# A change to a kernel

A Trainium2 kernel in Tile. Each change is traced through the code before it is run; then its result is given, and at the end why.

## The inputs

From the reference program:

~~~python
D_MODEL = 1024
BATCH = 1
SEQ = 1024
DEPTH = 2
GRID_W = 64
CTX_LEN = 256
N_MIXERS = 2
D_FF = 4 * D_MODEL
NORM_EPS = 1e-6
LRU_WIDTH = D_MODEL
LRU_HEADS = 4
LRU_BLOCK = LRU_WIDTH // LRU_HEADS
LRU_CONV = 4
LRU_CONV_LEFT = 2
LRU_C = 8.0
N_DIRS = 2
HYENA_ORDER = 2
HYENA_CONV = 3
HYENA_CONV_LEFT = 1
FILTER_BANDS = 16
FILTER_EMB = 1 + 2 * FILTER_BANDS
FILTER_HIDDEN = 64
FILTER_TARGET = 1e-2
FAST_DECAY_PCT = 0.3
SLOW_DECAY_PCT = 1.5
kernel_name = 'hybrid_rglru_hyena_diffusion_block'
~~~

The reference program's inputs, by name, type and shape:

~~~text
x: float32 [1, 1024, 1024]
c: float32 [1, 1024]
ctx: float32 [1, 256, 1024]
c_ctx: float32 [1024]
ada_w: float32 [2, 1024, 6144]
ada_b: float32 [2, 6144]
norm_g: float32 [2, 2, 1024]
mlp_w1: float32 [2, 1024, 4096]
mlp_w2: float32 [2, 4096, 1024]
lru_w_in: float32 [1, 1024, 2048]
lru_b_in: float32 [1, 2048]
lru_conv_w: float32 [1, 4, 1024]
lru_conv_b: float32 [1, 1024]
lru_w_a: float32 [1, 2, 4, 256, 256]
lru_b_a: float32 [1, 2, 4, 256]
lru_w_i: float32 [1, 2, 4, 256, 256]
lru_b_i: float32 [1, 2, 4, 256]
lru_lambda: float32 [1, 2, 1024]
lru_w_out: float32 [1, 1024, 1024]
lru_b_out: float32 [1, 1024]
hy_w_in: float32 [1, 1024, 3072]
hy_b_in: float32 [1, 3072]
hy_conv_w: float32 [1, 3, 3072]
hy_conv_b: float32 [1, 3072]
hy_fw1: float32 [1, 33, 64]
hy_fb1: float32 [1, 64]
hy_fw2: float32 [1, 64, 64]
hy_fb2: float32 [1, 64]
hy_fw3: float32 [1, 64, 64]
hy_fb3: float32 [1, 64]
hy_fw4: float32 [1, 64, 4096]
hy_freq: float32 [1, 64]
hy_skip: float32 [1, 2, 1024]
hy_w_out: float32 [1, 1024, 1024]
hy_b_out: float32 [1, 1024]
final_g: float32 [1024]
~~~

## The kernel

This version passes the check below. Parts that the changes do not touch are left out, as marked.

~~~python
import math
from contextlib import ExitStack
import concourse.bass as bass
import concourse.tile as tile
from concourse import mybir
from concourse._compat import with_exitstack
from concourse.masks import make_identity
F32 = mybir.dt.float32
F32R = mybir.dt.float32r
AF = mybir.ActivationFunctionType
ALU = mybir.AluOpType
PSUM = bass.MemoryType.PSUM
DRAM = bass.MemoryType.DRAM
P = 128
D = 1024
T = 1024
TC = 256
NT = 8
# ... lines 19 to 30 left out
FORD = list(range(1, 9)) + [0] + list(range(9, 16))
# ... lines 32 to 34 left out
def tile_block(ctx: ExitStack, tc: tile.TileContext, a, out, dbg=None):
# ... lines 36 to 40 left out
    misc = ctx.enter_context(tc.tile_pool(name="misc", bufs=1))
# ... lines 42 to 45 left out
    def nm(s):
        uid[0] += 1
        return f"{s}_{uid[0]}"
    def psum():
        return psp.tile([P, 512], F32, tag="ps", name=nm("ps"))
    def psum_st():
        return psa.tile([P, 512], F32, tag="st", name=nm("pst"))
# ... lines 53 to 59 left out
    def vcols(name, i, n):
        o, w = _OFF[name]
        return vec[:, o + i:o + i + n]
    ident = misc.tile([P, P], F32, name="ident")
    make_identity(nc, ident)
    onesr = misc.tile([P, P], F32R, name="ones")
    nc.vector.tensor_scalar(onesr, ident, 0.0, 1.0, op0=ALU.mult, op1=ALU.add)
    ones = onesr.bitcast(F32)
# ... lines 68 to 72 left out
    lsplit = [None, None]
    wp_ = [None]
    def open_w():
        st = ExitStack()
        wp = st.enter_context(tc.tile_pool(name=nm("wp"), bufs=3, reuse_waits="tile"))
        def load(ap, eng=nc.sync):
            raw = wp.tile([P, 1024], F32, tag="raw", name=nm("raw"), bufs=2)
            eng.dma_start(raw, ap)
            hi = wp.tile([P, 1024], F32R, tag="hi", name=nm("whi"))
# ... lines 82 to 85 left out
        wp_[0] = wp
# ... lines 87 to 89 left out
    def pin(ins):
        if pinned[0]:
            if pinned[0] is not True:
                tc.add_manual_dep(ins.ins, pinned[0], NOSYNC, reason="order")
            pinned[0] = ins.ins.name
        return ins
    def mm3(ps, wh, wl, rh, rl, start, stop):
        first = pin(nc.tensor.matmul(ps, wh, rh, start=start, stop=False))
        pin(nc.tensor.matmul(ps, wh, rl, start=False, stop=False))
        pin(nc.tensor.matmul(ps, wl, rh, start=False, stop=stop))
        return first
    def gemm(ps, w, off, rh, rl, ks, kt):
        for k in ks:
            o = off + k * P
            ins = mm3(ps, w[0][:, o:o + P], w[1][:, o:o + P], rh[k], rl[k], k == 0, k == kt - 1)
        return ins
    def gemm2(pp, w, off, rh, rl, kt):
        for k in range(kt):
            o = off + k * P
            wh, wl = w[0][:, o:o + P], w[1][:, o:o + P]
            for x, y, first, last in ((wh, rh, k == 0, False), (wh, rl, False, False), (wl, rh, False, k == kt - 1)):
                for c in range(2):
                    nc.tensor.matmul(pp[c], x, y[c][k], start=first, stop=last)
    cond = misc.tile([P, 2, 8], F32, name="cond")
    nc.scalar.activation(cond.rearrange("p a k -> p (a k)"), vcols("c", 0, 16), AF.Silu)
    mod = misc.tile([P, 2, 6, 8], F32, name="mod")
# ... lines 116 to 137 stand in the diff
        return [lambda j=j, k=k: step(j, k) for j in range(2) for k in range(NT)]
    def ada_half(pool, l, j, h):
        acc = pool.tile([P, 512], F32, tag="acc", name=nm("acc"), bufs=1)
        for k in range(NT):
            w = pool.tile([P, 512], F32, tag="adaw", name=nm("adaw"), bufs=2)
            c0 = j * D + h * 512
            nc.sync.dma_start(w, a["ada_w"][l, k * P:(k + 1) * P, c0:c0 + 512])
            s = cond[:, 0, k:k + 1]
            if k == 0:
                nc.vector.tensor_scalar(acc, w, s, None, op0=ALU.mult)
            else:
                nc.vector.scalar_tensor_tensor(acc, w, s, acc, op0=ALU.mult, op1=ALU.add)
        ps = psum_st()
        for t in range(4):
            nc.tensor.matmul(ps[:, t:t + 1], acc[:, t * P:(t + 1) * P], ones[:, 0:1], start=True, stop=True)
        nc.vector.tensor_tensor(mod[:, l, j, 4 * h:4 * h + 4], ps[:, 0:4], vcols("ada_b", 48 * l + 8 * j + 4 * h, 4), op=ALU.add)
    def norm_stats(pool, xs, n, keep, aside=False):
        acc = pool.tile([P, 512], F32, tag="nacc", name=nm("nacc"), bufs=2)[:, :n]
        for k in range(NT):
            norm_add(pool, acc, xs(k), k, aside)
        return norm_rms(pool, acc, n, keep)
    def norm_add(pool, acc, x, k, aside=False):
        sq = acc if k == 0 else pool.tile([P, 512], F32, tag="nsq", name=nm("nsq"), bufs=2)[:, :acc.shape[-1]]
# ... lines 161 to 166 left out
    def norm_rms(pool, acc, n, keep, pin=lambda ins: ins):
        nb = n // P
        ps = psum_st()
        for t in range(nb):
            pin(nc.tensor.matmul(ps[:, t:t + 1], acc[:, t * P:(t + 1) * P], ones[:, 0:1], start=True, stop=True))
        ms = pool.tile([P, 4], F32, tag="nms", name=nm("nms"), bufs=2)
        nc.vector.tensor_scalar(ms[:, :nb], ps[:, :nb], 1.0 / D, EPS, op0=ALU.mult, op1=ALU.add)
# ... lines 174 to 179 left out
        nc.vector.scalar_tensor_tensor(r[:, :nb], q[:, :nb], 1.5, r[:, :nb], op0=ALU.add, op1=ALU.mult)
        return r
    def norm_bcast(pool, r, n, bufs=2, pin=lambda ins: ins):
        nb = n // P
        dg = [pool.tile([P, 512], F32R, tag=t, name=nm("ndg"), bufs=bufs) for t in ("nt", "nu")]
        for t in range(nb):
            ts_ = slice(t * P, (t + 1) * P)
            nc.scalar.activation(dg[0][:, ts_], ident, AF.Identity, scale=r[:, t:t + 1])
            nc.vector.scalar_tensor_tensor(dg[1][:, ts_], ident, r[:, t:t + 1], dg[0][:, ts_].bitcast(F32), op0=ALU.mult, op1=ALU.subtract)
        rb = psum_rb()
        for t in range(2):
# ... lines 191 to 197 stand in the diff
            x = xs(k)
# ... lines 199 to 206 stand in the diff
            r = norm_stats(pool, lambda k: xs[k], n, pool) if r is None else r
            norm_apply(pool, lambda k: xs[k], r, n, scale, shift, uh, ul)
    scl = misc.tile([P, 4, 8], F32, name="scl")
    sclc = misc.tile([P, 8], F32, name="sclc")
    def make_scale(dst, g, sc):
        nc.vector.scalar_tensor_tensor(dst, sc, 1.0, g, op0=ALU.add, op1=ALU.mult)
    rn = misc.tile([P, 2, 8], F32, name="rn")
    def split(pool, tag, src, shape, bufs, hi_eng=None):
        h_ = pool.tile(shape, F32R, tag=tag + "h", name=nm(tag + "h"), bufs=bufs)
        if hi_eng == "v":
            nc.vector.tensor_copy(h_, src)
        else:
            nc.scalar.copy(h_, src)
        l_ = pool.tile(shape, F32R, tag=tag + "l", name=nm(tag + "l"), bufs=bufs)
        nc.vector.tensor_tensor(l_, src, h_.bitcast(F32), op=ALU.subtract)
        return h_, l_
    def filter_pos(fp):
        pos = fp.tile([66, 512], F32, tag="pos", name="pos")
        nc.sync.dma_start(pos, a["pos"])
# ... lines 226 to 238 left out
            s = fp.tile([P, 512], F32, tag="fs", name=nm("fs"), bufs=2)
# ... lines 240 to 249 left out
    def filter_mat(fp, h):
        lo, up = h[0:64], h[64:128]
        hh = fp.tile([P, 1024], F32, tag="hh", name="hh")
        nc.sync.dma_start(hh[0:64, 512:1024], up)
        nc.sync.dma_start(hh[64:128, 0:511], lo[:, 1:512])
        nc.sync.dma_start(hh[64:128, 1023:1024], lo[:, 0:1])
        nc.scalar.copy(hh[0:64, 0:512], lo)
        nc.vector.tensor_copy(hh[64:128, 511:1023], up)
        hpr = fp.tile([P, 2048], F32R, tag="hp", name="hp")
        hp = hpr.bitcast(F32).rearrange("p (g j t) -> p g j t", g=16, j=4)
        nc.gpsimd.memset(hp, 0.0)
        for half in range(2):
            src = hh[64 * half:64 * half + 64]
            if half:
                src = src[:, ::-1]
            src = src.rearrange("p (t m j g) -> p g m j t", t=16, m=2, j=4, g=8)
            dst = hp.rearrange("p (g m) j t -> p g m j t", m=2)[64 * half:64 * half + 64]
            for m in range(2):
                for j in range(4):
                    eng = nc.scalar.copy if j % 2 else nc.vector.tensor_copy
                    eng(dst[:, :, m, j, 16 * half:16 * half + 16], src[:, :, m, j, :])
        hph = fp.tile([P, 2048], F32R, tag="hph", name="hph")
        for q in range(4):
            cs = slice(512 * q, 512 * q + 512)
            nc.scalar.copy(hph[:, cs], hpr[:, cs].bitcast(F32))
            nc.gpsimd.tensor_tensor(hpr[:, cs], hpr[:, cs].bitcast(F32), hph[:, cs].bitcast(F32), op=ALU.subtract)
        for n, t in enumerate((hph, hpr)):
            nc.sync.dma_start(hpd[:, :, n].rearrange("g p c -> p g c"), t.bitcast(F32).rearrange("p (g c) -> p g c", g=16))
    def filters(fp):
        LAG = 2
        st = {}
        steps = [(u, g) for u in (0, 2, 1, 3) for g in list(range(1, 16)) + [0]]
        mf = fp.tile([P, 2, P], F32, name="mf")
        nc.sync.dma_start(mf, a["mf"])
        tpos = fp.tile([P, 16], F32, name="tpos")
        nc.sync.dma_start(tpos, a["tpos"])
        def fetch(u):
            w = fp.tile([P, 2, 512], F32R, tag="w4", name=nm("w4"), bufs=2)
            raw = fp.tile([P, 512], F32, tag="fe", name=nm("w4r"), bufs=2)
# ... lines 289 to 296 left out
        def head(i):
# ... lines 298 to 301 left out
            if g == 1:
                if u in (0, 1):
                    st["decay"] = fp.tile([P, 512], F32, tag="decay", name=nm("decay"), bufs=1)
                    nc.sync.dma_start(st["decay"], a["decay"][:, u * 512:(u + 1) * 512])
                st["acc", u] = fp.tile([P, 512], F32, tag="facc", name=nm("facc"), bufs=2)
            if g == 8 and i + 9 < len(steps):
                fetch(steps[i + 9][0])
            hp, w4, acc = st["hp"], st["w4", u], st["acc", u]
# ... lines 310 to 323 left out
        def tail(i):
# ... lines 325 to 330 left out
            if g == 0:
                acc = st["acc", u]
# ... lines 333 to 351 left out
        return [[pool.tile([P, n], F32, tag=f"x{c}{k}", name=nm("xl"), bufs=1) for k in range(NT)] for c, n in ((0, 512), (1, 512), (2, TC))]
# ... lines 353 to 356 left out
    TOKENS = ("B00 U00 A00 X10 S00 Z01 U01 A01 X11 S01 "
# ... lines 358 to 360 left out
    def lru(load, open_x, npool, close_n):
        su = ExitStack()
        ups = [su.enter_context(tc.tile_pool(name=f"lu{c}", bufs=1, reuse_waits="tile")) for c in range(3)]
        up = su.enter_context(tc.tile_pool(name="lu", bufs=1, reuse_waits="tile"))
        def utile(s_, c, dt=F32R):
            return ups[c].tile([P, 512], dt, tag=f"u{s_}{c}", name=nm("u"), bufs=8)
        with ExitStack() as st:
            uh, ul = [None] * 3, [None] * 3
            for c in range(2):
                uh[c], ul[c] = ([utile(s_, c) for _ in range(NT)] for s_ in "hl")
            both = [utile("", 2) for _ in range(NT)]
            uh[2], ul[2] = [t[:, :TC] for t in both], [t[:, TC:] for t in both]
            xt = x_tiles(npool)
            with ExitStack() as fst:
                fs = fst.enter_context(tc.tile_pool(name="fs", bufs=1, reuse_waits="tile"))
                first = ada_first(fs, wp_[0])
                h = filter_pos(fs)
# ... lines 378 to 380 left out
                make_scale(scl[:, 0], vcols("norm_g", 0, 8), mod[:, 0, 1])
                make_scale(sclc, vcols("norm_g", 0, 8), modc[:, 1])
                w0 = [load(a["lru_w_in"][m]) for m in (8, 9, 0)]
                for c in (1, 2):
                    x_load(xt, c)
                with tc.high_priority():
# ... lines 387 to 393 stand in the diff
            lam = vcols("lru_lambda", 0, 16)
            nc.scalar.activation(sv[0], lam, AF.Abs)
            nc.scalar.activation(sv[0], sv[0], AF.Exp, scale=-1.0)
            nc.vector.tensor_scalar(sv[1], sv[0], 2.0, None, op0=ALU.add)
            nc.vector.reciprocal(sv[1], sv[1])
# ... lines 399 to 401 left out
            for q in (17, 15, 13, 11, 9, 7, 5, 3, 1):
                nc.vector.tensor_tensor(sv[3], sv[3], sv[2], op=ALU.mult)
                nc.vector.tensor_scalar(sv[3], sv[3], 1.0 / q, None, op0=ALU.add)
            nc.vector.tensor_tensor(sv[3], sv[3], sv[1], op=ALU.mult)
            nc.vector.tensor_scalar(sv[2], lam, -1.0, 0.0, op0=ALU.mult, op1=ALU.max)
            nc.vector.scalar_tensor_tensor(sv[3], sv[3], 2.0, sv[2], op0=ALU.mult, op1=ALU.add)
            nc.vector.tensor_scalar(sp8[:, 0], sv[3], 4.0, None, op0=ALU.mult)
            nc.vector.tensor_scalar(sp8[:, 1], sv[3], -8.0, None, op0=ALU.mult)
            lt = st.enter_context(tc.tile_pool(name="lt", bufs=1, reuse_waits="tile"))
            for tag, dt, w, n in (("hf", F32, T, 1), ("T", F32, T + TC, 2), ("xl2", F32R, T + TC, 1), ("I", F32, T + TC, 2), ("R", F32, T + TC, 2),
                                  ("z", F32, T + TC, 1), ("xc", F32, T + TC, 3), ("g", F32, T, 2)):
                lt.tile([P, w], dt, tag=tag, name=nm(tag), bufs=n)
            lx = st.enter_context(tc.tile_pool(name="lx", bufs=1, side="right", reuse_waits="tile"))
            def conv(eng, dst, z, dt, w):
                zv = z.rearrange("p (r w) -> p r w", w=w)
                ov = dst.rearrange("p (r w) -> p r w", w=w)
                nc.scalar.activation(dst, z, AF.Identity, scale=vcol("lru_conv_w", 16 + dt), bias=vcol("lru_conv_b", dt))
                for tap_, so, si in ((0, slice(2, w), slice(0, w - 2)), (1, slice(1, w), slice(0, w - 1)),
                                     (3, slice(0, w - 1), slice(1, w))):
# ... lines 421 to 437 stand in the diff
                x_ = lt.tile([P, T + TC], F32, tag="xc", name=nm("xc"), bufs=3)
                with tc.high_priority():
                    conv(nc.vector, x_[:, T:], z[:, T:], dt, TC)
                    conv(nc.vector, x_[:, :T], z[:, :T], dt, 64)
# ... lines 442 to 448 stand in the diff
                zz = [lt.tile([P, T + TC], F32, tag=t, name=nm("z"), bufs=n) for t, n in (("z", 1), ("xc", 3))]
                g = lt.tile([P, T], F32, tag="g", name=nm("g"), bufs=2)
                GT[0, 0] = g
                for c in range(3):
                    n = 3 if c < 2 else 2
                    pp = [psum() for _ in range(n)]
                    pp = [p if c < 2 else p[:, :TC] for p in pp]
                    for k in range(NT):
                        for i in range(n):
                            gemm(pp[i], w0[i], 0, uh[c], ul[c], [k], NT)
                    for i in range(2):
                        nc.scalar.activation(zz[i][:, cols[c]], pp[i], AF.Identity, bias=vcol("lru_b_in", 8 + i))
                    if c < 2:
# ... lines 462 to 477 stand in the diff
                ins = nc.scalar.activation(*args, **kw)
                if alast[0]:
                    tc.add_manual_dep(ins.ins, alast[0], NOSYNC, reason="order")
                alast[0] = ins.ins.name
            def U(h, m):
# ... lines 483 to 488 stand in the diff
                    for ai in range(2):
                        tag = ("R", "I")[ai] if dt < 7 else (("xc", "z"), ("xc", "xl2"))[e][ai]
                        r = lt.tile([P, T + TC], F32, tag=tag, name=nm("r"), bufs={"z": 1, "xl2": 1, "xc": 3}.get(tag, 2))
                        b = vcol(("lru_b_a", "lru_b_i")[ai], 8 * e + dt)
                        for c in range(3):
                            if c < 2:
                                p = psum()
                            else:
                                if pcx is None:
                                    pcx = psum()
                                p = pcx[:, ai * TC:(ai + 1) * TC]
                            xh = [XC[h, k][1][:, cols[c]] for k in range(2)]
                            xl = [XC[h, k][2][:, cols[c]] for k in range(2)]
# ... lines 502 to 508 stand in the diff
                dt = 2 * h + m
                rs_ = RW[h, m]
                ws = []
                for e in range(2):
                    W = lt.tile([P, T + TC], F32, tag="T", name=nm("T"), bufs=2)
                    table(W, rs_[e][0], AF.Tanh, scale=sp8[:, 0, 8 * e + dt:8 * e + dt + 1])
                    ws.append(W)
                for e in range(2):
                    table(rs_[e][0], rs_[e][0], AF.Exp, scale=sp8[:, 1, 8 * e + dt:8 * e + dt + 1])
                for e in range(2):
                    (R, I), W = rs_[e], ws[e]
# ... lines 520 to 526 stand in the diff
                dt = 2 * h + m
                rs_, ws = RW.pop((h, m))
                for e in range(2):
                    table(ws[e], ws[e], AF.Sqrt, scale=-1.0)
                (R, I), W = rs_[0], ws[0]
                nc.vector.tensor_tensor(I, I, W, op=ALU.mult)
                nc.vector.tensor_tensor_scan(W[:, T:], R[:, T:], I[:, T:], 0.0, op0=ALU.mult, op1=ALU.add)
                hf = lt.tile([P, T], F32, tag="hf", name=nm("hf"), bufs=1)
                nc.vector.tensor_tensor_scan(hf, R[:, :T], I[:, :T], W[:, T + TC - 1:T + TC], op0=ALU.mult, op1=ALU.add)
                (R, I), W = rs_[1], ws[1]
                (nc.gpsimd if dt < 6 else nc.vector).tensor_tensor(I, I, W, op=ALU.mult)
                nc.vector.tensor_tensor_scan(W[:, ::-1], R[:, ::-1], I[:, ::-1], 0.0, op0=ALU.mult, op1=ALU.add)
                (nc.gpsimd if dt < 6 else nc.vector).tensor_tensor(hf, hf, W[:, :T], op=ALU.add)
                tap("h", hf, dt)
                (nc.gpsimd if dt < 6 else nc.vector).tensor_tensor(hf, hf, GT[h, m], op=ALU.mult)
                tap("y0", hf, dt)
                (nc.sync if dt < 6 else nc.gpsimd).dma_start(yd[dt], hf)
            yh, yl = [[], []], [[], []]
            def Y(k, c):
                y = utile("", 2, F32)
                (nc.sync if k < 6 else nc.gpsimd).dma_start(y, yd[k][:, cols[c]])
                h_, l_ = utile("h", c), utile("l", c)
                nc.scalar.copy(h_, y)
# ... lines 550 to 585 stand in the diff
            for k in late:
                nc.sync.dma_start(xs[k], a["xT"][k * P:(k + 1) * P])
        if True:
            g1 = mod[:, 0, 2]
            gb = gate_bias(g1, "lru_b_out")
            with tc.high_priority():
                for k in late:
                    nc.scalar.activation(xs[k], xs[k], AF.Identity, bias=gb[:, k:k + 1])
            def upd(m, c, ps):
                x = xs[m][:, cols[c]]
                nc.vector.scalar_tensor_tensor(x, ps, g1[:, m:m + 1], x, op0=ALU.mult, op1=ALU.add)
            for m in late:
                w = load(a["lru_w_out"][m], eng=nc.gpsimd if late.index(m) >= 2 else nc.sync)
                if m == late[-1]:
                    ps = psum()
                    gemm(ps, w, 0, yh[0], yl[0], range(6), 6)
                    upd(m, 0, ps)
                    continue
                pp = [psum(), psum()]
                gemm2(pp, w, 0, yh, yl, 6)
                for c in range(2):
                    upd(m, c, pp[c])
# ... lines 608 to 612 left out
            acc = nrm[0].tile([P, 512], F32, tag="nacc", name=nm("nacc"), bufs=2)
# ... lines 614 to 634 left out
        nc.vector.tensor_tensor(gb, g1, vcols(bname, 0, 8), op=ALU.mult)
        return gb
    def in_gemm(load, wap, n, uh, ul, use, first=3):
        ws = [load(wap(m)) for m in range(first)]
        for c in range(2):
            for m in range(first):
                ps = psum()
                for k in range(NT):
                    i0 = gemm(ps, ws[m], 0, uh[c], ul[c], [k], NT)
                    if c == 0 and (m, k) >= (first - 1, 2):
                        tc.add_manual_dep(i0.ins, spread[0].ins.name, NOSYNC, reason="order")
                use(m, c, ps)
        for m in range(first, n):
            w = load(wap(m))
            pp = [psum(), psum()]
# ... lines 650 to 652 left out
    def mlp(load, l, xs, r0, ada_step, fin=None, normed=lambda: None, hook=lambda: None):
        with ExitStack() as st:
            uh, ul = [None, None], [None, None]
            for c in (1, 0):
                if c == 0:
                    hp = st.enter_context(tc.tile_pool(name=nm("mh"), bufs=1, reuse_waits="tile"))
                up = st.enter_context(tc.tile_pool(name=nm("mu"), bufs=8, reuse_waits="tile"))
                uh[c], ul[c] = ([up.tile([P, 512], F32R, tag=f"u{s_}{c}", name=nm("u")) for _ in range(NT)] for s_ in "hl")
# ... lines 661 to 664 left out
            for fb in range(8):
                hh = [[None] * 4, [None] * 4]
                hl = [[None] * 4, [None] * 4]
# ... lines 668 to 673 left out
                    l_ = hp.tile([P, 512], F32R, tag="hl", name=nm("hl"), bufs=8)
# ... lines 675 to 686 left out
                def w2(q, mm, rnd):
                    pp = [psum() for c in rnd]
# ... lines 689 to 691 left out
                ws = {}
# ... lines 693 to 724 left out
    def hyena(load, xs, close_x, close_w, reopen_x, reopen_w):
        vst, bst = ExitStack(), ExitStack()
        units = [(0, 0), (0, 1), (1, 0), (1, 1)]
        cp = [None]
        with ExitStack() as st2:
            uh, ul = [None, None], [None, None]
            for c in range(2):
                up = st2.enter_context(tc.tile_pool(name=nm("hu"), bufs=8, reuse_waits="tile"))
                uh[c], ul[c] = ([up.tile([P, 512], F32R, tag="u" + s_, name=nm("u")) for _ in range(NT)] for s_ in "hl")
            if True:
                for c in range(2):
                    norm_split(nrm[0], [x[:, c * 512:(c + 1) * 512] for x in xs], 512, scl[:, 2], mod[:, 1, 0], uh[c], ul[c])
            gb = gate_bias(mod[:, 1, 2], "hy_b_out")
            for k in range(NT):
# ... lines 739 to 742 left out
            bp = bst.enter_context(tc.tile_pool(name="hb", bufs=1, side="right", reuse_waits="tile"))
            m1 = bp.tile([P, 2, P], F32, name="m1")
            nc.sync.dma_start(m1, a["m1"])
            V, X1, BIG = [None, None], [None, None], {}
            def vtile():
                return vp.tile([P, 8, 512], F32, tag="v", name=nm("v"))
            def s1(u, g):
                o, c = units[u]
                if g == 0 and u != 1:
                    BIG[u] = (cp[0] if u % 2 else xb).tile([P, 16, 512], F32, tag="big", name=nm("big"), bufs=1)
                for m in range(2):
                    ps = psum()
                    pin(nc.tensor.matmul(ps, m1[:, m], V[c][:, g], start=True, stop=True))
# ... lines 756 to 762 stand in the diff
            nc.vector.tensor_copy(cw[:, 3], vcols("hy_conv_b", 0, 24))
            for k in range(4):
                for o in range(2):
                    nc.vector.tensor_tensor(cw[:, k, 8 * o:8 * o + 8], cw[:, k, 8 * o:8 * o + 8], rn[:, o], op=ALU.mult)
            zp = st2.enter_context(tc.tile_pool(name="hz", bufs=1, reuse_waits="tile"))
            zt = {}
            def row(m):
                return m if m < 8 else (m + 8 if m < 16 else m - 8)
            def use(m, c, ps):
                cs = slice(c * 512, (c + 1) * 512)
                z = zp.tile([P, 512], F32, tag="z", name=nm("z"), bufs=2)
                r = row(m)
                nc.scalar.activation(z, ps, AF.Identity, bias=vcol("hy_b_in", r))
# ... lines 776 to 780 left out
                nc.vector.tensor_scalar(zo[:, cs], z, cw[:, 1, r:r + 1], cw[:, 3, r:r + 1], op0=ALU.mult, op1=ALU.add)
                nc.vector.scalar_tensor_tensor(ov[:, :, 1:], zv[:, :, :63], cw[:, 0, r:r + 1], ov[:, :, 1:], op0=ALU.mult, op1=ALU.add)
                nc.vector.scalar_tensor_tensor(ov[:, :, :63], zv[:, :, 1:], cw[:, 2, r:r + 1], ov[:, :, :63], op0=ALU.mult, op1=ALU.add)
# ... lines 784 to 788 left out
            def finish(m):
# ... lines 790 to 803 left out
                for g4 in range(2):
                    pt = psum()
                    for gg in range(4):
                        nc.tensor.transpose(pt[:, gg * P:(gg + 1) * P], src[:, 4 * g4 + gg], ident)
                    nc.scalar.copy(dst[c][:, 4 * g4:4 * g4 + 4, o:o + P], pt.rearrange("p (g d) -> p g d", g=4))
            order = list(range(15)) + list(range(16, 24)) + [15]
            in_gemm(load, lambda i: a["hy_w_in"][row(order[i])], 24, uh, ul, lambda i, c, ps: use(order[i], c, ps))
            for m in fin[-3:]:
                finish(m)
        close_w()
        with ExitStack() as st:
# ... lines 815 to 847 stand in the diff
                if o == 0:
                    if g == 0:
                        V[c] = vtile()
                    nc.vector.tensor_tensor(V[c][:, g], po, X1[c][:, g], op=ALU.mult)
                else:
                    nc.scalar.copy(V[c][:, g], po)
# ... lines 854 to 873 stand in the diff
                nc.vector.tensor_tensor(t2[lo], ps[up], kk[lo], op=ALU.mult)
                nc.vector.scalar_tensor_tensor(t2[up], ps[lo], -1.0, kk[lo], op0=ALU.mult, op1=ALU.mult)
                if f == 0:
# ... lines 877 to 899 stand in the diff
                Y[ct // 4].append(t)
                nc.sync.dma_start(t, x2d[ct])
            def back(ct):
                c, j = ct // 4, ct % 4
                yt = Y[c][j]
                xv = yt.rearrange("p (t g) -> p g t", g=8)
                for g4 in range(2):
                    pt = psum()
                    for gg in range(4):
                        pin(nc.tensor.transpose(pt[:, gg * P:(gg + 1) * P], V[c][:, 4 * g4 + gg, j * P:(j + 1) * P], ident))
                    nc.vector.tensor_tensor(xv[:, 4 * g4:4 * g4 + 4], pt.rearrange("p (g t) -> p g t", g=4),
                                            xv[:, 4 * g4:4 * g4 + 4], op=ALU.mult)
# ... lines 912 to 919 stand in the diff
                if i < 64:
                    if f == 0:
                        assert not side
                        if u == 3:
# ... lines 924 to 933 left out
                        ns, f0 = len(side), (0 if u == 0 else LAG + 1)
                    if i in late:
                        late[i]()
                    ys[i] = fstep(u, f)
                    while len(side) > ns - min(ns, -(-ns * (f - f0 + 1) // (13 - f0))):
                        side.pop(0)()
                if i >= LAG:
                    bstep((i - LAG) // 16, (i - LAG) % 16, ys.pop(i - LAG))
# ... lines 942 to 949 left out
        with ExitStack() as st:
# ... lines 951 to 955 left out
            yh, yl = [[], []], [[], []]
            last = [None]
            def ysplit(ct, th):
                y = Y[ct // 4][ct % 4][:, th * 512:(th + 1) * 512]
                h_ = yp[ct // 4].tile([P, 512], F32R, tag="yh", name=nm("yh"))
                l_ = yl0[:, 2 * ct + th] if ct < 4 else yp[1].tile([P, 512], F32R, tag="yl", name=nm("yl"))
# ... lines 962 to 969 left out
            ws = [load(a["hy_w_out"][0, 0])]
# ... lines 971 to 977 left out
            for m in range(NT):
                if m % 2 == 0 and m:
                    ws.append(load(a["hy_w_out"][0, m // 2]))
                pp = [psum(), psum()]
# ... lines 982 to 1018 left out
    def open_n():
        nst[0] = ExitStack()
        nrm[0] = nst[0].enter_context(tc.tile_pool(name=nm("nrm"), bufs=1, side="right", reuse_waits="tile"))
    def reopen_x():
        xst[0] = ExitStack()
        return xst[0].enter_context(tc.tile_pool(name=nm("xb"), bufs=1, side="right", reuse_waits="tile"))
    def reopen_w():
        wst[0], load = open_w()
        nrm[0] = wst[0].enter_context(tc.tile_pool(name=nm("nrm"), bufs=1, reuse_waits="tile"))
        nrm[0].tile([P, 8], F32, tag="shift", name=nm("shift"))
# ... lines 1029 to 1045 left out
    with ExitStack() as st:
        adap = st.enter_context(tc.tile_pool(name="adap", bufs=1, reuse_waits="tile"))
        ffst, todo = ExitStack(), []
        def normed():
            nst[0].close()
            todo.extend(filters(ffst.enter_context(tc.tile_pool(name="ff", bufs=1, side="right", reuse_waits="tile"))))
# ... lines 1052 to 1066 left out
    with ExitStack() as st:
        op = st.enter_context(tc.tile_pool(name="fo", bufs=1, reuse_waits="tile"))
        acc, rbs = {}, {}
        def fin0(m, o, n):
            c = o // 512
            if m == 0:
                acc[c] = nrm[0].tile([P, 512], F32, tag="nacc", name=nm("nacc"), bufs=2)
# ... lines 1074 to 1085 left out
def _consts():
# ... lines 1087 to 1091 left out
    t2 = 32 * (gm & 1) + 8 * (q >> 1) + (gm >> 1)
# ... lines 1093 to 1097 left out
    m2 = np.zeros((16, P, P))
    mi = np.zeros((16, P, P))
# ... lines 1100 to 1113 left out
    m2[0][:, 96:128] = np.where(r == 1, -s1, 0)
    mi[0][0:32] = np.where(r == 0, 2 * c0, 0).T
    mi[0][64:96] = np.where(r == 0, -2 * s0, 0).T
    mi[0][0] = np.where(rp == 0, 1.0, 0)
    mi[0][64] = np.where(rp == 0, alt, 0)
    mi[0][32:64] = np.where(r == 1, 2 * c1, 0).T
    mi[0][96:128] = np.where(r == 1, -2 * s1, 0).T
    mi /= N
    m2 = np.concatenate([-m2[:, :, :64], m2[:, :, 64:], m2[:, :, :64]], 2)
    mi[:, :64] *= -1
    def coef(t1, sc):
        an = 2 * np.pi * (np.outer(t1, np.arange(16)) % 32) / 32
        c = sc * np.stack([np.cos(an), -np.sin(an)], 1)
        c[:, 0, 0] = 1
        c[:, 1, 0] = (-1.0) ** t1
        return c.reshape(len(t1), 32)
    c1_, d1_ = coef(np.arange(32), 1.0), coef(np.arange(16), 2.0)
    m1 = np.zeros((2, 16, 8, 4, 32))
    md = np.zeros((2, 4, 32, 16, 8))
    mf = np.zeros((2, 4, 32, 4, 32))
    for j in range(4):
        for m in range(2):
            m1[m, :, 4 * m + j, j, :] = c1_[:16]
# ... lines 1137 to 1145 stand in the diff
    f32 = np.float32
    L = T
    t = np.linspace(0.0, 1.0, L, dtype=f32)[:, None]
    w = f32(2.0 * math.pi / L) * np.arange(L, dtype=f32)[:, None]
    bands = np.linspace(1e-4, 15, 16, dtype=f32)
    pos = np.concatenate([t, np.cos(bands * w), -np.sin(bands * w)], -1).astype(f32)
    back = (L - np.arange(L)) % L
    pos2 = np.ascontiguousarray(np.concatenate([pos[:512].T, pos[512:].T], 0))
    deltas = np.abs(np.linspace(math.log(1e-2) / 1.5, math.log(1e-2) / 0.3, D, dtype=f32))
# ... lines 1155 to 1161 stand in the diff
    def col(v):
        return np.asarray(v).reshape(-1, P).T
    def rep(v):
        v = np.asarray(v).reshape(64, 1)
        return np.concatenate([v, v], 0)
# ... lines 1167 to 1173 left out
    A["ada_w"] = np.ascontiguousarray(i["ada_w"])
# ... lines 1175 to 1230 left out
~~~

## The check

Each version is built for the chip and then run in the instruction-level simulator with its race detector on. The run must end, and the outputs must be finite and agree with the reference within bounds. A version can fail by a data race, a semaphore race, a deadlock, NaN or inf, wrong values, a read of memory that it has not written, or a refusal by the build. The simulator fills memory that was never written with NaN and refuses most reads of bytes that still belong to an earlier tile. Tile gives a tile its slot at its first write; tiles of one tag take their slots in the order in which the code first writes them, while other ready work may be reordered; a deadlock over slots is found when the kernel is built. The race detector takes semaphore waits and drains, with what follows from them, as order. Queue order serves between TensorE's matmuls and transposes, except in the row-tile case below; on another engine it does not order a compute instruction's write after an earlier compute instruction's read, whatever the distance. It also counts as data races, when nothing orders them, two engines on one PSUM bank and 32-partition quadrant, reads included; two matmuls from different row tiles of one tiling mode into one bank and quadrant; and two Pool instructions in which different Q7 cores both read or both write the same 16 partitions, the cores being counted from each operand's start partition. A wait on an engine's compute instruction covers its earlier compute instructions. Most reads of SBUF or PSUM bytes last written under another tensor's name are refused, padding included.

## Change 1, to the kernel above

~~~diff
--- before.py
+++ after.py
@@ -116,22 +116,28 @@
     modc = misc.tile([P, 2, 8], F32, name="modc")
     def ada_first(pool, wpool):
         pp = {}
+        ws = {}
         def step(j, k):
             tag = ("raw", "hi", "lo", "hi", "lo", "raw", "hi", "lo")[k]
             w = wpool.tile([P, 1024], F32R if tag != "raw" else F32, tag=tag, name=nm("afw"), bufs=2 if tag == "raw" else 3)
-            w = w.bitcast(F32) if tag != "raw" else w
+            ws[k] = w = w.bitcast(F32) if tag != "raw" else w
             nc.sync.dma_start(w, a["ada_w"][0, k * P:(k + 1) * P, j * D:(j + 1) * D])
             if k == 0:
-                pp[j] = [psum(), psum()]
-            for h in range(2):
-                nc.tensor.matmul(pp[j][h][0:2, :], cond[:, :, k], w[:, h * 512:(h + 1) * 512], start=(k == 0), stop=(k == NT - 1))
+                pp[j] = psum()
+            if k % 2 == 0:
+                return
+            for i in (0, 1):
+                for h in range(2):
+                    r = 64 * i + 32 * h
+                    nc.tensor.matmul(pp[j][r:r + 2, :], cond[:, :, k - 1 + i], ws[k - 1 + i][:, h * 512:(h + 1) * 512], start=(k == 1), stop=(k == NT - 1))
             if k == NT - 1:
+                row = pool.tile([P, 2, 512], F32, tag="acc", name=nm("arow"), bufs=1)[0:2]
                 pt = psum()
                 for h in range(2):
-                    row = pool.tile([P, 512], F32, tag="acc", name=nm("arow"), bufs=1)[0:2]
-                    nc.scalar.copy(row, pp[j][h][0:2, :])
+                    nc.scalar.copy(row[:, h], pp[j][32 * h:32 * h + 2])
+                    nc.vector.tensor_tensor(row[:, h], pp[j][64 + 32 * h:66 + 32 * h], row[:, h], op=ALU.add)
                     for t in range(4):
-                        nc.tensor.transpose(pt[:, 8 * h + 2 * t:8 * h + 2 * t + 2], row[:, t * P:(t + 1) * P], ident[0:2, 0:2])
+                        nc.tensor.transpose(pt[:, 8 * h + 2 * t:8 * h + 2 * t + 2], row[:, h, t * P:(t + 1) * P], ident[0:2, 0:2])
                 pv = pt[:, 0:16].rearrange("p (t a) -> p t a", a=2)
                 nc.vector.tensor_tensor(mod[:, 0, j], pv[:, :, 0], vcols("ada_b", 8 * j, 8), op=ALU.add)
                 nc.vector.tensor_tensor(modc[:, j], pv[:, :, 1], vcols("ada_b", 8 * j, 8), op=ALU.add)
@@ -191,7 +197,7 @@
             spread[0] = pin(nc.tensor.matmul(rb[:, :n], onesr, dg[t][:, :n], start=t == 0, stop=t == 1))
         return rb[:, :n]
     spread = [None]
-    applied = [None, None]
+    applied, rounded = [None, None], [None]
     def norm_apply(pool, xs, r, n, scale, shift, uh, ul, inplace=False):
         rb = r if r.shape[-1] == n else norm_bcast(pool, r, n, 1 if inplace else 2)
         for k in range(NT):
@@ -199,8 +205,11 @@
             t = x if inplace else pool.tile([P, 512], F32, tag="nt", name=nm("nt"), bufs=2)
             nc.vector.tensor_tensor(t, x, rb, op=ALU.mult)
             u = x if inplace else pool.tile([P, 512], F32, tag="nu", name=nm("nu"), bufs=2)
-            nc.scalar.activation(u, t, AF.Identity, scale=scale[:, k:k + 1], bias=shift[:, k:k + 1])
-            nc.scalar.copy(uh[k], u)
+            if inplace and k % 4 == 1:
+                nc.vector.tensor_scalar(u, t, scale[:, k:k + 1], shift[:, k:k + 1], op0=ALU.mult, op1=ALU.add)
+            else:
+                nc.scalar.activation(u, t, AF.Identity, scale=scale[:, k:k + 1], bias=shift[:, k:k + 1])
+            rounded[0] = nc.scalar.copy(uh[k], u)
             applied[k % 2] = (nc.vector if k % 2 else nc.gpsimd).tensor_tensor(ul[k], u, uh[k].bitcast(F32), op=ALU.subtract)
     def norm_split(pool, xs, n, scale, shift, uh, ul, r=None):
         with tc.high_priority():
@@ -387,7 +396,8 @@
                     for c, n in ((0, 512), (1, 512), (2, TC)):
                         r = norm_stats(npool, lambda k: xt[c][k], n, npool)
                         norm_apply(npool, lambda k: xt[c][k], r, n, scl[:, 0] if c < 2 else sclc, mod[:, 0, 0] if c < 2 else modc[:, 0], uh[c], ul[c], True)
-                filter_mat(fs, h)
+                with tc.issue_after(rounded[0].ins), tc.issue_after(applied[0].ins), tc.issue_after(applied[1].ins):
+                    filter_mat(fs, h)
             close_n()
             sp8 = up.tile([P, 2, 16], F32, name="sp8")
             sv = [up.tile([P, 16], F32, tag=f"sv{i}", name=f"sv{i}") for i in range(4)]
@@ -421,17 +431,19 @@
                     eng.scalar_tensor_tensor(ov[:, :, so], zv[:, :, si], vcol("lru_conv_w", 8 * tap_ + dt),
                                                    ov[:, :, so], op0=ALU.mult, op1=ALU.add)
             XC, GT = {}, {}
+            mixed = [None]
             cols = (slice(0, 512), slice(512, T), slice(T, T + TC))
             def X(h, m):
                 dt = 2 * h + m
                 w = load(a["lru_w_in"][8 + dt])
+                estep(lsplit[1])
                 z = lt.tile([P, T + TC], F32, tag="z", name=nm("z"), bufs=1)
                 for c in (2, 0, 1):
                     ps = psum()
                     p = ps if c < 2 else ps[:, :TC]
-                    gemm(p, w, 0, uh[c], ul[c], range(NT), NT)
+                    last = gemm(p, w, 0, uh[c], ul[c], range(NT), NT)
                     nc.scalar.activation(z[:, cols[c]], p, AF.Identity, bias=vcol("lru_b_in", 8 + dt))
-                    estep()
+                efin(last)
                 mix(h, m, z)
             def mix(h, m, z):
                 dt = 2 * h + m
@@ -442,7 +454,7 @@
                     xh = lx.tile([P, T + TC], F32R, tag="xh", name=nm("xh"), bufs=3)
                     nc.scalar.copy(xh, x_)
                     xl = (lt if dt % 3 == 2 else lx).tile([P, T + TC], F32R, tag="xl2" if dt % 3 == 2 else "xl", name=nm("xl"), bufs=1 if dt % 3 == 2 else 2)
-                    nc.vector.tensor_tensor(xl, x_, xh.bitcast(F32), op=ALU.subtract)
+                    mixed[0] = nc.vector.tensor_tensor(xl, x_, xh.bitcast(F32), op=ALU.subtract)
                 tap("xl", x_[:, :T], dt)
                 XC[h, m] = (x_, xh, xl)
             def B(h, m):
@@ -462,16 +474,16 @@
                         table(g[:, cols[c]], pp[2], AF.Gelu_apprx_tanh, bias=vcol("lru_b_in", 0))
                 for i in range(2):
                     mix(0, i, zz[i])
-                estep()
+                estep(mixed[0])
             def Z(h, m):
                 dt = 2 * h + m
                 w = load(a["lru_w_in"][dt])
+                estep(lsplit[1])
                 g = lt.tile([P, T], F32, tag="g", name=nm("g"), bufs=2)
                 for c in range(2):
                     ps = psum()
                     gemm(ps, w, 0, uh[c], ul[c], range(NT), NT)
                     table(g[:, cols[c]], ps, AF.Gelu_apprx_tanh, bias=vcol("lru_b_in", dt))
-                    estep()
                 GT[h, m] = g
             alast = [None]
             def table(*args, **kw):
@@ -483,6 +495,7 @@
                 dt = 2 * h + m
                 rs_ = []
                 w = load(a["lru_w_g"][h, m])
+                estep(lsplit[1])
                 for e in range(2):
                     pcx = None
                     tl = []
@@ -502,7 +515,6 @@
                             gemm(p, w, (e * 2 + ai) * 2 * P, xh, xl, range(2), 2)
                             table(r[:, cols[c]], p, AF.Sigmoid, bias=b)
                         tl.append(r)
-                        estep()
                     rs_.append(tl)
                 RW[h, m] = rs_
             def A(h, m):
@@ -520,7 +532,8 @@
                     nc.gpsimd.tensor_tensor(I, I, XC[h, m][0], op=ALU.mult)
                     nc.vector.scalar_tensor_tensor(W, R, 1.0, W, op0=ALU.add, op1=ALU.mult)
                     nc.scalar.activation(R, W, AF.Identity, scale=-1.0, bias=1.0)
-                    nc.vector.scalar_tensor_tensor(W, W, 2.0, W, op0=ALU.subtract, op1=ALU.mult)
+                    ins = nc.vector.scalar_tensor_tensor(W, W, 2.0, W, op0=ALU.subtract, op1=ALU.mult)
+                estep(ins)
                 RW[h, m] = rs_, ws
             RW = {}
             def S(h, m):
@@ -550,36 +563,46 @@
                 nc.vector.tensor_tensor(l_, y, h_.bitcast(F32), op=ALU.subtract)
                 yh[c].append(h_)
                 yl[c].append(l_)
-            eacc = {}
-            def E(j, k):
-                if k == 0:
-                    eacc[j] = lt.tile([P, T], F32, tag="hf", name=nm("eacc"), bufs=1)
-                acc = eacc[j]
-                w = wp_[0].tile([P, 1024], F32, tag="raw", name=nm("eraw"), bufs=2)
-                nc.sync.dma_start(w, a["ada_w"][0, k * P:(k + 1) * P, j * D:(j + 1) * D])
-                if k == 0:
-                    nc.vector.tensor_scalar(acc, w, cond[:, 0, k:k + 1], None, op0=ALU.mult)
-                else:
-                    nc.vector.scalar_tensor_tensor(acc, w, cond[:, 0, k:k + 1], acc, op0=ALU.mult, op1=ALU.add)
-                if k < NT - 1:
+            estate = [2, 0, 0, None, None]
+            def efetch():
+                j, h, q = estate[:3]
+                w = wp_[0].tile([P, 2, 512], F32, tag="raw", name=nm("eraw"), bufs=2)
+                nc.sync.dma_start(w, a["ada_w"][0, 2 * q * P:(2 * q + 2) * P, j * D + 512 * h:j * D + 512 * h + 512].rearrange("(k p) c -> p k c", k=2))
+                estate[4] = w
+            def estep(anchor):
+                j, h, q, acc, w = estate
+                if j > 4 or q > 3:
                     return
-                ps = psum_st()
-                for t in range(8):
-                    nc.tensor.matmul(ps[:, t:t + 1], acc[:, t * P:(t + 1) * P], ones[:, 0:1], start=True, stop=True)
-                nc.vector.tensor_tensor(mod[:, 0, j], ps[:, 0:8], vcols("ada_b", 8 * j, 8), op=ALU.add)
-                if j == 4:
+                if q == 0:
+                    estate[3] = acc = lt.tile([P, T], F32, tag="hf", name=nm("eacc"), bufs=1)
+                if w is None:
+                    efetch()
+                    w = estate[4]
+                with tc.issue_after(anchor.ins):
+                    for i in range(2):
+                        k = 2 * q + i
+                        if k == 0:
+                            nc.vector.tensor_scalar(acc[:, :512], w[:, i], cond[:, 0, k:k + 1], None, op0=ALU.mult)
+                        else:
+                            nc.vector.scalar_tensor_tensor(acc[:, :512], w[:, i], cond[:, 0, k:k + 1], acc[:, :512], op0=ALU.mult, op1=ALU.add)
+                estate[2:] = q + 1, acc, None
+                if q < 3:
+                    efetch()
+            def efin(anchor):
+                j, h, q, acc, w = estate
+                if q < 4:
+                    return
+                with tc.issue_after(anchor.ins):
+                    ps = psum_st()
+                    for t in range(4):
+                        nc.tensor.matmul(ps[:, t:t + 1], acc[:, t * P:(t + 1) * P], ones[:, 0:1], start=True, stop=True)
+                nc.vector.tensor_tensor(mod[:, 0, j, 4 * h:4 * h + 4], ps[:, 0:4], vcols("ada_b", 8 * j + 4 * h, 4), op=ALU.add)
+                if (j, h) == (4, 1):
                     make_scale(scl[:, 1], vcols("norm_g", 8, 8), mod[:, 0, 4])
-            etodo = [(2, k) for k in range(NT)]
-            def estep():
-                if etodo:
-                    E(*etodo.pop(0))
-            for i, tok in enumerate(TOKENS.split()):
-                if tok[0] == "S":
-                    while etodo:
-                        estep()
+                estate[:] = (j + h, 1 - h, 0, None, None)
+            for tok in TOKENS.split():
                 dict(B=B, X=X, Z=Z, U=U, A=A, S=S, Y=Y)[tok[0]](int(tok[1]), int(tok[2]))
-                if tok in ("S00", "S01"):
-                    etodo.extend((3 + int(tok[2]), k) for k in range(NT))
+            assert estate[:3] == [5, 0, 0]
         xs = open_x()
         late = [2, 3, 4, 5, 6, 7, 0, 1]
         with tc.high_priority():
@@ -756,7 +779,7 @@
                     e = bp.tile([P, 512], F32, tag="e", name=nm("e"), bufs=3)
                     nc.scalar.copy(e, ps)
                     b = prow(2 * g + m)
-                    nc.sync.dma_start(BIG[u][b:b + 29:4], e)
+                    (nc.scalar if cp[0] else nc.sync).dma_start(BIG[u][b:b + 29:4], e)
             cw = up.tile([P, 4, 24], F32, tag="cw", name="cw", bufs=1)
             for k in range(3):
                 nc.vector.tensor_copy(cw[:, k], vcols("hy_conv_w", 24 * k, 24))
@@ -815,33 +838,22 @@
             cp[0] = bst.enter_context(tc.tile_pool(name="hd", bufs=1, side="right", reuse_waits="tile"))
             cA = st.enter_context(tc.tile_pool(name="hca", bufs=1, reuse_waits="tile"))
             cpool = st.enter_context(tc.tile_pool(name="hcb", bufs=1, reuse_waits="tile"))
-            LAG = 2
-            E2 = 5
+            LAG = 3
             BIG[1] = cp[0].tile([P, 16, 512], F32, tag="big", name=nm("big"), bufs=1)
-            m2 = {}
-            for q in (0, 1, 3, 2):
-                m2[q] = [cA.tile([P, 4, P], F32R, name=f"m2{n}{q}") for n in "hl"]
-            for tag, dt, n in (("ah", F32R, 2), ("al", F32R, 2), ("kk", F32, 2), ("t1", F32, 2), ("t2", F32, 2), ("y", F32, LAG)):
-                cpool.tile([P, 512], dt, tag=tag, name=nm(tag), bufs=n)
-            mih = cpool.tile([P, 10, P], F32R, name="mih")
-            mil = cpool.tile([P, 10, P], F32R, name="mil")
-            mif = cpool.tile([P, 6, P], F32, name="mif")
+            m2 = [cA.tile([P, 4, 192], F32, name=f"m2{q}") for q in range(4)]
+            mi = [cA.tile([P, 4, P], F32, name=f"mi{q}") for q in range(4)]
+            for tag, n in (("kk", 3), ("t1", 3), ("t2", 3), ("y", LAG + 1)):
+                cpool.tile([P, 512], F32, tag=tag, name=nm(tag), bufs=n)
             md = cp[0].tile([P, 2, P], F32, name="md")
-            m2f = cA.tile([P, 16, P], F32, name="m2f")
-            nc.sync.dma_start(m2f, a["m2f"])
             def load_m2(q):
-                for n in range(2):
-                    nc.gpsimd.dma_start(m2[q][n], a["m2w"][n, :, 4 * q:4 * q + 4])
-            def load_mif(o):
-                nc.sync.dma_start(mif[:, o:o + 3], a["mif"][:, o:o + 3])
-            def load_mi(o):
-                for t, n in ((mih, 0), (mil, 1)):
-                    nc.gpsimd.dma_start(t[:, o:o + 5], a["mi"][n, :, o:o + 5])
+                nc.gpsimd.dma_start(m2[q], a["m2"][:, 4 * q:4 * q + 4])
+            def load_mi(q):
+                nc.gpsimd.dma_start(mi[q], a["mi"][:, 4 * q:4 * q + 4])
             def s2p(u, g):
                 o, c = units[u]
                 po = psum()
                 for m in range(2):
-                    e = cp[0].tile([P, 512], F32, tag="e2", name=nm("e2"), bufs=E2)
+                    e = cp[0].tile([P, 512], F32, tag="e2", name=nm("e2"), bufs=6)
                     b = prow(2 * g + m)
                     nc.sync.dma_start(e, BIG[u][b:b + 29:4])
                     pin(nc.tensor.matmul(po, md[:, m], e, start=(m == 0), stop=(m == 1)))
@@ -854,20 +866,17 @@
             def fstep(u, j):
                 o, c = units[u]
                 f = FORD[j]
-                ft = cA.tile([P, 512], F32, tag="ft", name=nm("ft"), bufs=3)
+                ft = cA.tile([P, 512], F32, tag="ft", name=nm("ft"), bufs=8)
                 nc.sync.dma_start(ft, fd[u, f])
-                ah = cpool.tile([P, 512], F32R, tag="ah", name=nm("ah"), bufs=2)
-                al = cpool.tile([P, 512], F32R, tag="al", name=nm("al"), bufs=2)
-                nc.scalar.copy(ah, BIG[u][:, f])
-                (nc.gpsimd if j % 2 else nc.vector).tensor_tensor(al, BIG[u][:, f], ah.bitcast(F32), op=ALU.subtract)
+                w = m2[j // 4][:, j % 4]
                 pk = psum()
-                pin(nc.tensor.matmul(pk, m2f[:, f], ft, start=True, stop=True))
-                kk = cpool.tile([P, 512], F32, tag="kk", name=nm("kk"), bufs=2)
+                pin(nc.tensor.matmul(pk, w[:, 64:192], ft, start=True, stop=True))
+                kk = cpool.tile([P, 512], F32, tag="kk", name=nm("kk"), bufs=3)
                 nc.scalar.copy(kk, pk)
                 ps = psum()
-                mm3(ps, m2[j // 4][0][:, j % 4], m2[j // 4][1][:, j % 4], ah, al, True, True)
-                t1 = cpool.tile([P, 512], F32, tag="t1", name=nm("t1"), bufs=2)
-                t2 = cpool.tile([P, 512], F32, tag="t2", name=nm("t2"), bufs=2)
+                pin(nc.tensor.matmul(ps, w[:, 0:128], BIG[u][:, f], start=True, stop=True))
+                t1 = cpool.tile([P, 512], F32, tag="t1", name=nm("t1"), bufs=3)
+                t2 = cpool.tile([P, 512], F32, tag="t2", name=nm("t2"), bufs=3)
                 lo, up = slice(0, 64), slice(64, 128)
                 nc.vector.tensor_tensor(t1[lo], ps[lo], kk[up], op=ALU.mult)
                 nc.vector.tensor_tensor(t1[up], ps[up], kk[up], op=ALU.mult)
@@ -877,23 +886,12 @@
                     nc.vector.tensor_copy(t1[64:65], t2[0:1])
                     nc.vector.memset(t2[0:1], 0.0)
                     nc.vector.memset(t2[64:65], 0.0)
-                mid = 3 <= j < 13
-                y = cpool.tile([P, 512], F32R if mid else F32, tag="y", name=nm("y"), bufs=LAG)
-                if not mid:
-                    nc.vector.tensor_tensor(y, t1, t2, op=ALU.add)
-                    return y, None
-                nc.vector.tensor_tensor(t1, t1, t2, op=ALU.add)
-                yh = cpool.tile([P, 512], F32R, tag="yh", name=nm("yh"), bufs=LAG)
-                nc.scalar.copy(yh, t1)
-                yl = y
-                (nc.gpsimd if j % 2 else nc.vector).tensor_tensor(yl, t1, yh.bitcast(F32), op=ALU.subtract)
-                return yh, yl
+                y = cpool.tile([P, 512], F32, tag="y", name=nm("y"), bufs=LAG + 1)
+                nc.gpsimd.tensor_tensor(y, t1, t2, op=ALU.add)
+                return y
             def bstep(u, j, y):
                 ps = psum()
-                if y[1] is not None:
-                    mm3(ps, mih[:, j - 3], mil[:, j - 3], y[0], y[1], True, True)
-                else:
-                    pin(nc.tensor.matmul(ps, mif[:, j if j < 3 else j - 10], y[0], start=True, stop=True))
+                pin(nc.tensor.matmul(ps, mi[j // 4][:, j % 4], y, start=True, stop=True))
                 nc.scalar.copy(BIG[u][:, FORD[j]], ps)
             Y = [[], []]
             def gate(ct, t):
@@ -912,8 +910,10 @@
                 tap("v2", yt, ct)
             ys, side = {}, []
             load_m2(0)
-            late = {1: lambda: load_mif(0), 2: lambda: (nc.sync.dma_start(md, a["md"]), load_m2(1)), 3: lambda: load_mi(0),
-                    6: lambda: (load_m2(2), load_mi(5)), 9: lambda: (load_m2(3), load_mif(3))}
+            nc.sync.dma_start(md, a["md"])
+            load_mi(0)
+            late = {1: lambda: load_m2(1), 3: lambda: load_mi(1), 5: lambda: load_m2(2), 7: lambda: load_mi(2),
+                    9: lambda: load_m2(3), 11: lambda: load_mi(3)}
             pinned[0] = True
             for i in range(64 + LAG):
                 u, f = i // 16, i % 16
@@ -1137,9 +1137,6 @@
             md[m, j, :, :, 4 * m + j] = d1_.T
         mf[:, j, :, j, :] = c1_
     mf[1, 0, 16, 0, :] = c1_[0]
-    def two(m):
-        hi = (m.view(np.int32) & np.int32(-4096)).view(np.float32)
-        return np.stack([hi, m - hi], 0)
     def lay(m, w=P):
         m = m.reshape(-1, P, w).transpose(1, 0, 2)
         return np.ascontiguousarray(m.astype(np.float32))
@@ -1155,7 +1152,7 @@
     full = np.concatenate([t, t[back]], 0)
     tpos = np.ascontiguousarray(full.reshape(32, 2, 4, 8).transpose(3, 1, 2, 0).reshape(16, P).T)
     decay = np.ascontiguousarray(np.broadcast_to(-deltas, (P, D)))
-    return dict(m1=lay(m1), md=lay(md), mf=lay(mf), m2w=two(lay(m2[FORD][:, :, :P])), m2f=lay(m2[:, :, 64:]), mi=two(lay(mi[FORD[3:13]])), mif=lay(mi[FORD[:3] + FORD[13:]]), pos=pos2, tpos=tpos, decay=decay)
+    return dict(m1=lay(m1), md=lay(md), mf=lay(mf), m2=lay(m2[FORD], 192), mi=lay(mi[FORD]), pos=pos2, tpos=tpos, decay=decay)
 def _layout(i):
     import numpy as np
     A = {}
~~~

### Trace

1. Hunks in order.
- `ada_first`: one PSUM tile `pp[j]`, four groups at partitions 0, 32, 64, 96; `row` becomes [P,2,512], tag "acc".
- `rounded` added; `norm_apply` moves k=1,5 to VectorE when in place.
- `filter_mat` placed under three `issue_after`.
- `X`, `mix`, `B`, `Z`, `U`, `A`: `estep(anchor)` and `efin` calls move.
- `E` replaced by `efetch`/`estep`/`efin`: tags "raw" (bufs 2), "hf" (bufs 1), `mod[:,0,j]`.
- `s1`: DMA queue is ScalarE once `cp[0]` exists.
- Hyena: LAG 3, fp32 `m2`, `mi`, larger bufs, `fstep`/`bstep` use single matmuls, new `late`.
- `_consts`: `two` removed, new `m2` (192 wide) and `mi`.

2. `ada_first` groups. k=1: i=0 uses `ws[0]`, rows 0 and 32; i=1 uses `ws[1]`, rows 64 and 96; all `start=True`. k=7 uses `ws[6]`, `ws[7]` with stop. Do four starts in one bank clear each other? The Trainium skill, "PSUM — Partial Sum Buffer", states that the zero region is the bank times the quadrants written, so each group keeps its bits. All operands start at SBUF partition 0, so these are column tiles of one row tile. `ws[k-1]` and `ws[k]` carry different tags for every pair (raw/hi, lo/hi, lo/raw, hi/lo), so holding the even tile one step longer fits the slots. Evacuation: h=0 copies rows 0:2 and adds 64:66; h=1 copies 32:34 and adds 96:98. Even plus odd k gives the full sum, with one PSUM input per op, and Tile orders the bank. Closed, apart from the builder's handling of an output at partition 96, which the printed lines do not decide.

3. `norm_apply`: `tensor_scalar` with two fp32 pointer scalars computes t·scale+shift, the same as the activation. `filter_mat` depends on `h` only; the norm ops do not depend on it, so the NoSync edges form no cycle.

4. `estep` state by hand over the printed tokens "B00 U00 A00 X10 S00 Z01 U01 A01 X11 S01". Start [2,0,0].
- B00: q=0, `acc` of tag "hf" allocated and written, q→1, fetch.
- U00: q=1→2. A00: q=2→3. X10: q=3→4, then `efin` runs four column-sum matmuls, writes `mod[:,0,2,0:4]`, state (2,1,0).
- S00 allocates `hf`; the last reader of `acc` precedes it.
- Z01, U01, A01, X11 repeat this for (2,1), giving state (3,0,0), then S01.
Could `acc` be open across an `S`, with "hf" at bufs=1? Not in these tokens. Six rounds are needed for the assert `[5,0,0]`; lines 358 to 360 hold the remaining tokens. Four heads with m=0,1 give eight X targets, of which `B` mixes (0,0) and (0,1) itself, leaving six X tokens and six `efin` calls: (2,0),(2,1),(3,0),(3,1),(4,0),(4,1). The count matches. After that `j > 4` returns at once.

5. Tag "raw", two slots, shared with `load`. B00 fetches w(q0), consumes it, fetches w(q1). U00 loads its raw tile into the other slot, then consumes w(q1) and fetches w(q2). Live tiles: one prefetched `eraw` and one `load` raw. The consumer of `eraw` is ordered after `lsplit[1]`, presumably the split of the raw just loaded (lines 82 to 85 left out); that raw needs a slot released by w(q0), whose readers come earlier in the code. In A00 the anchor is A's own last VectorE op, and w(q2) is already resident. At q=3 nothing is prefetched. A second slot is always obtainable; no cycle appears. [P,2,512] fp32 is 4096 bytes, the tag's size. The DMA view "(k p) c -> p k c" is on the DRAM side, rows 2q·128 to (2q+2)·128, up to 1024 at q=3. `acc[:, :512]` is written at k=0 and `efin` reads t·128 for t<4, all inside it.

6. Readers of `mod[:,0,2]`, `mod[:,0,3]`, `scl[:,1]` come after the token loop (`g1 = mod[:, 0, 2]`), by which point both halves are written. `make_scale` fires at (4,1) once both halves of j=4 exist.

7. Hyena constants. `m2` is the 192-wide concatenation [-lo, up, lo]. Old: `m2w` = `m2[FORD][:,:,:P]` indexed by j; `m2f` = `m2[:,:,64:]` indexed by f. New: `w = m2[j//4][:, j%4]` is `m2[FORD[j]]` = `m2[f]`; `w[:,0:128]` and `w[:,64:192]` match both. j=0: f=1, tile 0 slot 0; j=8: f=0, tile 2 slot 0; j=15: f=15, tile 3 slot 3. `mi[FORD]` indexed by j matches the old `mif`/`mi` split. `lay(m2[FORD], 192)` gives [128,16,192]. DMAs are fp32 to fp32. The fp32 matmul replaces a three-term split, with no loss of precision implied. `A` takes the new keys through lines left out.

8. Load before first use. `late[i]()` precedes `fstep`. m2[1] is needed at i=4 (loaded at 1), m2[2] at 8 (5), m2[3] at 12 (9). `bstep` j runs at i=j+3: mi[1] at 7 (3), mi[2] at 11 (7), mi[3] at 15 (11). `md` loads before the loop. Each write precedes its read.

9. Slots. `y`: written at i, read at i+3 after `fstep(i+3)`; four live, bufs=4. Does `fstep` read `BIG[u][:,f]` before `bstep` overwrites it? Read at j, written at j+3, and FORD entries are distinct. The side schedule uses `f0 = LAG+1 = 4`: side work for the previous unit starts at f=4, after its last `bstep` at f=2; all of it is drained at f=12 since (f-f0+1)/(13-f0)=1. Lines 924 to 933 are left out.

10. GpSimd `y = t1 + t2`: SBUF only, all operands from partition 0, so each core keeps its 16 partitions. Neighbours on the Pool queue are the next `y` add on other tiles and the `m2`/`mi` DMA issues. `t1`, `t2` are fully written in both halves; Tile supplies the waits on VectorE. The ScalarE-queue DMA in `s1` reads `e` after `nc.scalar.copy`, a dependency tracked by Tile.

11. Space in the convolution phase, KiB per partition. `cA` old: m2 16 + m2f 8 + ft 6 = 30; new: 12 + 8 + 16 = 36. `cpool` old: ah, al, kk, t1, t2, y, yh 4 each = 28, mih+mil 10, mif 3 = 41; new: 6+6+6+8 = 26. e2: 10 to 12. Net 81 to 74, a fall. In `fs`, "acc" grows by 2 KiB; the total there cannot be formed.

12. Weighing. No certain fault was found. Remaining possibilities, in the order met: a build refusal over the 2 KiB growth or the partition-96 output, a slot cycle among the unseen tokens, then numerical tolerance. The riskiest new access is four accumulation groups in one bank, closed by `r = 64 * i + 32 * h`, which gives each its own quadrant. The forecast is a pass.

Verdict before the run: it passes the check (chance of passing: 66 in 100).

### Result

The version passed the check.

## Why change 1 passed

A near version failed with a data race:

~~~text
PsumBankConflict: PSUM bank conflict (core 0): PE WRITE(ps_88_270) and the earlier PE WRITE(ps_88_270) both use PSUM bank 4, partitions 0-31, and nothing orders them: the earlier instruction is PE instruction #29 and engine PE is only synchronized with PE instructions through #25. PSUM collision: two Tensor Engine matmuls from different row tiles (stationary operands at SBUF partitions 0 and 32, tiling mode 32x128) write the same PSUM bank quadrant (partitions 0-127 and 0-127) without ordering. The PE array runs different row tiles of one tiling mode concurrently; on trn2 this is NRT error 1004 (PSUM_COLLISION) at 4 or more fp32 columns per matmul and silently wrong sums at 1-2 columns.
[cut]
~~~

From that version to this one:

~~~diff
--- before.py
+++ after.py
@@ -132,16 +132,14 @@
                     nc.tensor.matmul(pp[j][r:r + 2, :], cond[:, :, k - 1 + i], ws[k - 1 + i][:, h * 512:(h + 1) * 512], start=(k == 1), stop=(k == NT - 1))
             if k == NT - 1:
-                row = pool.tile([P, 512], F32, tag="acc", name=nm("arow"), bufs=1)
-                for r in (0, 32, 64, 96):
-                    (nc.scalar.copy if r % 64 else nc.vector.tensor_copy)(row[r:r + 2], pp[j][r:r + 2])
+                row = pool.tile([P, 2, 512], F32, tag="acc", name=nm("arow"), bufs=1)[0:2]
                 pt = psum()
-                for r in (0, 32, 64, 96):
+                for h in range(2):
+                    nc.scalar.copy(row[:, h], pp[j][32 * h:32 * h + 2])
+                    nc.vector.tensor_tensor(row[:, h], pp[j][64 + 32 * h:66 + 32 * h], row[:, h], op=ALU.add)
                     for t in range(4):
-                        o = r // 4 + 2 * t
-                        nc.tensor.matmul(pt[:, o:o + 2], row[r:r + 2, t * P:(t + 1) * P], ident[r:r + 2, r:r + 2], start=True, stop=True)
-                pv = pt[:, 0:32].rearrange("p (i t a) -> p i t a", i=2, a=2)
-                for m_, n in ((mod[:, 0, j], 0), (modc[:, j], 1)):
-                    nc.vector.tensor_tensor(m_, pv[:, 0, :, n], vcols("ada_b", 8 * j, 8), op=ALU.add)
-                    nc.vector.tensor_tensor(m_, pv[:, 1, :, n], m_, op=ALU.add)
+                        nc.tensor.transpose(pt[:, 8 * h + 2 * t:8 * h + 2 * t + 2], row[:, h, t * P:(t + 1) * P], ident[0:2, 0:2])
+                pv = pt[:, 0:16].rearrange("p (t a) -> p t a", a=2)
+                nc.vector.tensor_tensor(mod[:, 0, j], pv[:, :, 0], vcols("ada_b", 8 * j, 8), op=ALU.add)
+                nc.vector.tensor_tensor(modc[:, j], pv[:, :, 1], vcols("ada_b", 8 * j, 8), op=ALU.add)
         return [lambda j=j, k=k: step(j, k) for j in range(2) for k in range(NT)]
     def ada_half(pool, l, j, h):
~~~

The most fragile place is the evacuation of `pp[j]` in `ada_first`. The four groups sit at PSUM partitions 0, 32, 64 and 96 through `r = 64 * i + 32 * h`, and they must be turned into columns of one bank, `pt`. The passing version first gathers them onto partitions 0 and 1: `row = pool.tile([P, 2, 512], ...)[0:2]`, a `nc.scalar.copy` and an add per `h`. All eight transposes then read `row[:, h, t * P:(t + 1) * P]` with `ident[0:2, 0:2]`, so they belong to one row tile, and queue order serves.

The near version left the rows where they were and ran `nc.tensor.matmul(pt[:, o:o + 2], row[r:r + 2, ...], ident[r:r + 2, r:r + 2], ...)` for r of 0, 32, 64, 96. The stationary operands started at different SBUF partitions while every output covered partitions 0-127 of one bank. The message names partitions 0 and 32, so `ps_88_270` is likely `pt` and the pair likely its r=0 and r=32 matmuls. The rule is in the message and in the Trainium skill, "PSUM — Partial Sum Buffer": different row tiles of one tiling mode may not write one bank and quadrant unsynchronised; disjoint columns do not help. The two agree, error 1004 or silently wrong sums. The kernel before the change also transposed from a `[0:2]` row. The chip: not run.

The trace in hindsight. The forecast was right. Step 2 held the deciding place: it closed the four groups by quadrant, noted that their operands start at SBUF partition 0, and traced the evacuation onto `row[:, h]`. It never tested the transposes into `pt` for row tiles, the spot where the near version broke, and step 12 named the groups as the riskiest access instead. Steps 4, 5, 7 and 9 rested on left-out lines: the remaining tokens, `lsplit[1]`, the new `A` keys, the side schedule. The result settles, for the build and simulator, the partition-96 output, the 2 KiB growth of "acc", slot cycles among unseen tokens, the `[5, 0, 0]` assert and the tolerance.

To carry over. When a change spreads matmul results over several PSUM quadrants and later feeds them back through TensorE, check the SBUF start partition of each follow-up matmul's or transpose's operands: those of one tiling mode that write one bank and quadrant must share a row tile or be separated by a wait or an explicit drain.
